# A change to a kernel

A Trainium2 kernel in raw Bass. Each change is traced through the code before it is run; then its result is given, and at the end why.

## The inputs

From the reference program:

~~~python
D_MODEL = 1024
BATCH = 1
SEQ = 256
DEPTH = 2
N_MIXERS = 2
N_NSA_LAYERS = (DEPTH + 1) // 2
N_HG_LAYERS = DEPTH // 2
EPS = 1e-6
ROPE_THETA = 10000.0
NSA_HEADS = 16
NSA_KV_GROUPS = 4
NSA_HPG = NSA_HEADS // NSA_KV_GROUPS
NSA_HEAD_DIM = D_MODEL // NSA_HEADS
NSA_Q_W = NSA_HEADS * NSA_HEAD_DIM
NSA_KV_W = NSA_KV_GROUPS * NSA_HEAD_DIM
NSA_IN = 2 * NSA_Q_W + 6 * NSA_KV_W + 3 * NSA_HEADS
CMP_BLOCK = 32
CMP_STRIDE = 16
CMP_HIDDEN = 4 * NSA_HEAD_DIM
SEL_BLOCK = 64
SEL_TOPK = 16
WINDOW = 512
NSA_QBLOCK = 128
HG_EXPAND = 128
HG_HEADS = D_MODEL // HG_EXPAND
HG_KDIM = HG_EXPAND
HG_VDIM = D_MODEL // HG_HEADS
HG_K_W = HG_HEADS * HG_KDIM
HG_V_W = HG_HEADS * HG_VDIM
HG_IN = 2 * HG_K_W + 2 * HG_V_W
HG_CHUNK = 64
kernel_name = "nsa_hgrn2_interleaved_hybrid"
_drawn_inputs = setup_inputs
def setup_inputs(seed: int = 0) -> dict:
    key = jax.random.key(seed)
    ks = jax.random.split(key, 16)
    nrm = lambda k, shape: jax.random.normal(k, shape, jnp.float32)
    w = lambda k, shape, fan_in: nrm(k, shape) * fan_in ** -0.5
    hd = NSA_HEAD_DIM
    return {
        "x": nrm(ks[0], (BATCH, SEQ, D_MODEL)),
        "norm_w": 1.0 + 0.01 * nrm(ks[1], (DEPTH, D_MODEL)),
        "nsa_w_in": w(ks[2], (N_NSA_LAYERS, D_MODEL, NSA_IN), D_MODEL),
        "nsa_pe_k": 0.02 * nrm(ks[3], (N_NSA_LAYERS, CMP_BLOCK, hd)),
        "nsa_pe_v": 0.02 * nrm(ks[4], (N_NSA_LAYERS, CMP_BLOCK, hd)),
        "nsa_wk1": w(ks[5], (N_NSA_LAYERS, CMP_BLOCK * hd, CMP_HIDDEN), CMP_BLOCK * hd),
        "nsa_wk2": w(ks[6], (N_NSA_LAYERS, CMP_HIDDEN, hd), CMP_HIDDEN),
        "nsa_wv1": w(ks[7], (N_NSA_LAYERS, CMP_BLOCK * hd, CMP_HIDDEN), CMP_BLOCK * hd),
        "nsa_wv2": w(ks[8], (N_NSA_LAYERS, CMP_HIDDEN, hd), CMP_HIDDEN),
        "nsa_w_out": w(ks[9], (N_NSA_LAYERS, NSA_Q_W, D_MODEL), NSA_Q_W),
        "hg_w_in": w(ks[10], (N_HG_LAYERS, D_MODEL, HG_IN), D_MODEL),
        "hg_lb_logits": 0.5 * nrm(ks[11], (DEPTH, HG_K_W)),
        "hg_norm": 1.0 + 0.01 * nrm(ks[12], (N_HG_LAYERS, HG_V_W)),
        "hg_w_out": w(ks[13], (N_HG_LAYERS, HG_V_W, D_MODEL), HG_V_W),
        "final_norm": 1.0 + 0.01 * nrm(ks[14], (D_MODEL,)),
    }
def setup_inputs(seed=0):
    import zlib
    import numpy as np
    out = dict(_drawn_inputs(seed))
    spreads = {}
    factors = {'norm_w': 6.819,
     'nsa_pe_k': 8.0,
     'nsa_pe_v': 32.893,
     'hg_norm': 60.462,
     'final_norm': 33.144}
    for name, (base, spread) in spreads.items():
        noise = np.random.default_rng([zlib.crc32(name.encode()), seed]).standard_normal(out[name].shape)
        drawn = base * np.exp(spread * noise) if base else spread * noise
        out[name] = __import__('jax').numpy.asarray(drawn.astype(out[name].dtype))
    for name, factor in factors.items():
        out[name] = (out[name] * factor).astype(out[name].dtype)
    return out
~~~

## The kernel

This version passes the check below. Parts that the changes do not touch are left out, as marked.

~~~python
from contextlib import ExitStack
import numpy as np
import concourse.bass as bass
from concourse import mybir
P = 128
D = 1024
S = 256
KT = D // P
TT = S // P
UW = 512
H, G, R, HD = 16, 4, 4, 64
CB, CS, NC, NP_ = 32, 16, 15, 32
CH = 256
HH = 8
EPS = 1e-6
NEG = -1e30
NQ = 4
LEVELS = [1, 2, 4, 8, 16, 32, 64]
F32 = mybir.dt.float32
FR = mybir.dt.float32r
BF16 = mybir.dt.bfloat16
U8 = mybir.dt.uint8
ALU = mybir.AluOpType
ACT = mybir.ActivationFunctionType
AX = mybir.AxisListType
NSA_Q, NSA_KC, NSA_KS, NSA_KW, NSA_GL, NSA_Z = 0, 1024, 1536, 2048, 2560, 2608
UNITS = [("nsa", NSA_KC), ("nsa", NSA_KS), ("nsa", NSA_KW), ("nsa", NSA_Q), ("nsa", NSA_Q + UW),
         ("nsa", NSA_Z), ("nsa", NSA_Z + UW), ("nsa_out", 0), ("nsa_out", UW),
         ("hg", 2048), ("hg", 2560), ("hg", 1024), ("hg", 0), ("hg", 1536), ("hg", 512),
         ("hg", 3072), ("hg", 3584), ("hg_out", 0), ("hg_out", UW)]
U_KC, U_KS, U_KW, U_Q0, U_Q1, U_Z0, U_Z1, U_O0, U_O1 = range(9)
V_V0, V_V1, V_F0, V_Q0, V_F1, V_Q1, V_Z0, V_Z1, V_O0, V_O1 = range(9, 19)
NRAW = 2
NS = 3
ITEMS = [(0, gp, 2 * gp + g2, rp, None) for gp in range(2) for g2 in range(2) for rp in range(2)]
ITEMS += [(1, gp, 2 * gp + g2, rp, b) for gp in range(2) for g2 in range(2) for rp in range(2)
          for b in range(2)]
NI = len(ITEMS)
JOBS = [(i, gp) for i in range(2) for gp in range(2)]
ITEM_JOB = [JOBS.index((it[0], it[1])) for it in ITEMS]
JOB_LAST = [max(n for n in range(NI) if ITEM_JOB[n] == j) for j in range(4)]
JOB_FIRST = [min(n for n in range(NI) if ITEM_JOB[n] == j) for j in range(4)]
Z_ORDER = [(V_Z0, 0), (V_Z1, 0), (V_Z0, 1), (V_Z1, 1)]
STEPS_L = ["diag"] + LEVELS
BEFORE = (4, 4, 2, 0, 1, 1, 0, 1, 3)
ACT_TURNS = ()
AMONG = (10, 11, 22)
def schedule():
    out = []
    def add(*step, banks=()):
        out.append((step, tuple(banks)))
    def pa(u, t, bank, slices=range(4)):
        for sl in slices:
            add("pa", u, t, sl, banks=(bank,))
    def pb(u, m2, bank, slices=range(4)):
        for sl in slices:
            add("pb", u, m2, sl, banks=(bank,))
    def stage(j):
        for half in range(2):
            add("stage", j, half, banks=(4 + half,))
    for t in range(TT):
        for q in range(2):
            add("hT", 0, t, q, banks=(4 + 2 * t + q,))
    pb(U_KC, 0, 0)
    pb(U_KC, 1, 1)
    pa(U_KS, 0, 2)
    pa(U_KS, 1, 3)
    stage(0)
    add("cmp1", 0, banks=(6,))
    pa(U_KW, 0, 0)
# ... lines 71 to 90 left out
    def filler(n):
        for _ in range(n):
            if fill:
                step, bank = fill.pop(0)
                add(*step, banks=(bank,))
# ... lines 96 to 159 left out
    for step, bank in zs:
# ... lines 161 to 173 left out
def bank_key(step):
    if step[0] in ("pa", "pb"):
        return step[:3]
    if step[0] == "pv":
        return ("pv", ITEM_JOB[step[1]])
    return step
SCHEDULE = schedule()
# ... lines 181 to 183 left out
    for n, (step, banks) in enumerate(SCHEDULE):
# ... lines 185 to 194 left out
USES, LAST = bank_uses()
UNIT_FIRST, UNIT_LAST = {}, {}
for _n, (_step, _) in enumerate(SCHEDULE):
# ... lines 198 to 200 left out
def split_places():
    places, before = ({}, {}), 0
    for u in range(2, len(UNITS)):
        free, used = UNIT_LAST[u - 2], UNIT_FIRST[u]
        for q in range(NQ):
            before = n = max(before, min(used - 1, free + SPREAD.get(u, SPREAD[0])[q]))
            assert n < used
            places[0].setdefault(n, []).append((u, q))
            places[1].setdefault(min(used - 1, n + LAG), []).append((u, q))
    return places
SPREAD = {0: (1, 3, 5, 7), 2: (8, 8, 9, 10), 7: (10, 18, 28, 38), 8: (30, 38, 46, 54), 18: (3, 4, 6, 7), 16: (1, 3, 7, 10), 10: (3, 5, 7, 9)}
GATED_LAG = 2
LAG = 1
SPLIT_HI_AT, SPLIT_LO_AT = split_places()
def program(nc, t_in, out):
    with ExitStack() as ctx:
        def sb(name, shape, dt=F32, scope=ctx):
            return scope.enter_context(nc.sbuf_tensor(name, shape, dt))
# ... lines 219 to 225 left out
        ident = sb("ident", [P, P])
        ident_r = sb("ident_r", [P, P], FR)
        ident_b = sb("ident_b", [P, P], BF16)
        tri_b = sb("tri_b", [P, P], BF16)
        rope = sb("rope", [P, 4, TT, HD])
        rope_c = sb("rope_c", [P, 2, HD])
        c_mask = sb("c_mask", [P, TT, NP_])
        c_valid = sb("c_valid", [P, TT])
        l_mask = sb("l_mask", [P, len(LEVELS), P], U8)
        pe_t = sb("pe_t", [P, 2, CS])
        w2 = sb("w2", [P, 2, 2, HD])
        lbl = sb("lbl", [P, 2, HH])
        lb = sb("lb", [P, 6, HH])
# ... lines 239 to 246 left out
        nsa = ExitStack()
# ... lines 248 to 250 left out
        q2 = sb("q2", [P, H, S], FR, nsa)
        k2 = sb("k2", [P, 2, 2, G, S], FR, nsa)
        v_tok = sb("v_tok", [P, TT, 2, G, HD], F32, nsa)
        l_land = v_tok[:].rearrange("p t b g d -> p (t b g d)")[:, 0:len(LEVELS) * P]
        kc_pad = sb("kc_pad", [P, 2, G, P], FR, nsa)
        vc_bd = sb("vc_bd", [P, 2, P], F32, nsa)
        zT = sb("zT", [P, KT, S], F32, nsa)
        xn = zT[:].rearrange("p k s -> p (k s)").rearrange("p (t d) -> p t d", t=TT)
# ... lines 259 to 261 left out
        rp = sb("rp", [P, 3, UW], F32, pre)
# ... lines 263 to 265 left out
        tri = kcr[:, 0:2].rearrange("p a d -> p (a d)")
        kcs = sb("kcs", [P, 2, P], FR, pre)
        wg = sb("wg", [P, KT, 48], F32, pre)
        wg_hi = sb("wg_hi", [P, KT, 48], FR, pre)
        wg_lo = sb("wg_lo", [P, KT, 48], FR, pre)
# ... lines 271 to 286 left out
        fg = sb("fg", [P, HH, S], F32, hg)
        ft = sb("ft", [P, HH, S], F32, hg)
        attn = sb("attn", [P, TT, HH, P], F32, hg)
        attx = sb("attx", [P, HH, P], F32, hg)
        v_hg = sb("v_hg", [P, TT, D], F32, hg)
        z_hg = sb("z_hg", [P, TT, D], F32, hg)
        y_hg = sb("y_hg", [P, TT, D], F32, hg)
        junk = sb("junk", [P, D], BF16, hg)
        hg.close()
        bank = [ctx.enter_context(nc.psum_tensor(f"bank{b}", [P, 512], F32)) for b in range(8)]
        def sem(name):
            return ctx.enter_context(nc.semaphore(name))
        raw_in = [sem(f"raw_in{i}") for i in range(NRAW)]
        first_in = [sem(f"first_in{q}") for q in range(NQ)]
        w1_in = [sem(f"w1_in{kv}") for kv in range(2)]
        x_in = [sem(f"x_in{t}") for t in range(TT)]
        const_in = sem("const_in")
        wg_in = sem("wg_in")
        g_in = [sem(f"g_in{i}") for i in range(4)]
        hi_done = sem("hi_done")
        lo_done = sem("lo_done")
        ident_in = sem("ident_in")
# ... lines 309 to 314 left out
        idents = sem("idents")
        eps_set = sem("eps_set")
        sumsq = sem("sumsq")
        root = sem("root")
        x_g = sem("x_g")
        rstd = sem("rstd")
        normed = sem("normed")
        r_ab = sem("r_ab")
# ... lines 323 to 328 left out
        wg_hi_d = sem("wg_hi_d")
        wg_lo_d = sem("wg_lo_d")
# ... lines 331 to 341 left out
        lb_v = sem("lb_v")
# ... lines 343 to 357 left out
        def wait_full(eng, key):
            b, k = USES[key]
            eng.wait_ge(filled[b], k + 1)
        def wait_taken(eng, key):
            b, k = USES[key]
            eng.wait_ge(drained[b], k + 1)
        def full(key):
            return filled[USES[key][0]]
        def taken(key):
            return drained[USES[key][0]]
        def bk(key):
            return bank[USES[key][0]]
        def wait_residual(eng, u, t):
            wait_taken(eng, ("pa", u, t))
            wait_taken(eng, ("pa", u + 1, t))
        def wait_unit_used(eng, u):
            wait_full(eng, bank_key(SCHEDULE[UNIT_LAST[u]][0]))
        def wait_pv(eng, it):
            if it == JOB_LAST[ITEM_JOB[it]]:
                wait_full(eng, ("pv", ITEM_JOB[it]))
            else:
                eng.wait_ge(pv_done, it + 1 - sum(j < it for j in JOB_LAST))
        def bc(ap, n, at):
            shape = list(ap.shape)
            return ap.unsqueeze(at).broadcast_to(shape[:at] + [n] + shape[at:])
        def level_totals(s, hh):
            hs = slice(4 * hh, 4 * hh + 4)
            if s == 1:
                return fg[:, hs]
            at = S - 2 * S // s
            return ft[:, hs, at:at + S // s]
        def skipped(lv):
            return LEVELS[lv - 1] if lv and LEVELS[lv - 1] >= 16 else 0
        def totals(s, hh):
            return level_totals(s, hh).rearrange("p h (b u) -> p h b u", u=2)
        def scale_item(pool, it):
            pool.wait_ge(scale_d, it + 1)
            nb = 4 if ITEMS[it][0] == 0 else 2
            v = lambda ap: ap.rearrange("p (a b) -> p a b", a=nb)
            pb_ = prob[:, it % (NS + 1)]
            nc.gpsimd.tensor_tensor(v(pb_), v(pb_), bc(scl[:, it, 0:nb], 512 // nb, 2),
                                    ALU.mult).then_inc(scaled, 1)
        def split_parts(u, q):
            if u not in (U_Z0, U_Z1):
                sl = slice(2 * q, 2 * q + 2)
                return [(w_hi[:, u % 2, sl], raw[:, u % NRAW, sl], w_lo[:, u % 2, sl])]
            tile = lambda w, kk: w[:, u % 2, kk].rearrange("p (r g d) -> p r g d", r=R, d=HD)
            return [(tile(w_hi, kk), raw[:, u % NRAW, kk].rearrange("p (g r d) -> p r g d", r=R, d=HD), tile(w_lo, kk))
                    for kk in (2 * q, 2 * q + 1)]
        CONST_LOADS = [(rope[:], t_in["c_rope"]), (rope_c[:], t_in["c_rope_c"]), (c_mask[:], t_in["c_mask"]),
                       (c_valid[:], t_in["c_valid"]), (tri, t_in["c_tri"]), (l_land, t_in["c_levels"].rearrange("p l q -> p (l q)")),
                       (pe_t[:], t_in["pe"]), (lbl[:], t_in["lb"]),
                       (w2[:, 0], t_in["w2k"].rearrange("(c p) d -> p c d", p=P)),
                       (w2[:, 1], t_in["w2v"].rearrange("(c p) d -> p c d", p=P))]
        N_CONST = len(CONST_LOADS)
        STAGE = [(U_KS, 0), (U_KS, 1), (U_KW, 0), (U_KW, 1), (U_Q0, 0), (U_Q0, 1), (U_Q1, 0), (U_Q1, 1)]
        block = ctx.enter_context(nc.Block())
        def load_w1(eng, kv):
            w = t_in["w1" + kv].rearrange("(a j d) h -> a d j h", a=2, d=HD)
            for a in range(2):
                eng.dma_start(w1[a * HD:(a + 1) * HD], w[a]).then_inc(w1_in["kv".index(kv)], 16)
        @block.sync
        def _(sp):
            sp.dma_start(x[:, 0], t_in["x"][0:P, :]).then_inc(x_in[0], 16)
            sp.dma_start(ident[:], t_in["ident"]).then_inc(ident_in, 16)
            for u, (kind, col) in enumerate(UNITS):
                if u == NRAW:
                    sp.dma_start(wg[:], t_in["nsa"][:, NSA_GL:NSA_Z].rearrange("(k p) n -> p k n", p=P)).then_inc(wg_in, 16)
                    for dst, src in CONST_LOADS:
                        sp.dma_start(dst, src).then_inc(const_in, 16)
                    load_w1(sp, "k")
                if u >= NRAW:
                    sp.wait_ge(lo_done, NQ * (u - NRAW + 1))
                dst = raw[:, u % NRAW]
                w = t_in[kind][:, col:col + UW]
# ... lines 433 to 451 left out
        def raw_count(u):
            return 16 * sum(4 if UNITS[m][0] == "nsa_out" else 2 for m in range(u % NRAW, u + 1, NRAW) if m)
        @block.tensor
        def _(pe):
            def mm(o, lhsT, rhs, start, stop):
                return nc.tensor.matmul(o, lhsT, rhs, start=start, stop=stop, skip_group_check=True)
            def parts(u, sl_first, kk):
                pe.wait_ge(lo_done, NQ * u + kk // 2 + 1)
            def act_ready(L, t, u):
                if u in (U_O0, U_O1):
                    pe.wait_ge(y_lo, 2 * t + 2)
                elif u in (V_O0, V_O1):
                    for q in range(2):
                        wait_taken(pe, ("yT", t, q))
                else:
                    for q in range(2):
                        wait_taken(pe, ("hT", L, t, q))
            for n, (step, banks) in enumerate(SCHEDULE):
                kind = step[0]
                key = bank_key(step)
                b, k = USES[key]
                ps = bank[b]
                first = not any(bank_key(s) == key for s, _ in SCHEDULE[:n])
                last_of_bank = LAST[key] == n
                if first and k > 0:
                    pe.wait_ge(drained[b], k)
                if kind == "hT":
                    _, L, t, q = step
                    pe.wait_ge(normed, TT * L + t + 1)
                    if n == 0:
                        pe.wait_ge(ident_in, 16)
                    src = xn[:, t] if L == 0 else xn_1 if t == 0 else y_hg[:, t]
                    for j in range(4):
# ... lines 485 to 648 left out
        HI_KEYS = [step for step, _ in SCHEDULE if step[0] in ("hT", "yT")]
        def squares(act, norm, t):
            unused = stg[:, 0].rearrange("p c q -> p (c q)") if norm == 0 else xn_1 if (norm, t) == (1, 0) else junk[:]
            nc.scalar.activation(unused, x[:, t], ACT.Square, accum_out=stat[:, norm, 0, t:t + 1]).then_inc(sumsq, 1)
            act.wait_ge(sumsq, TT * norm + t + 1)
            act.wait_ge(eps_set, 1)
            nc.scalar.activation(stat[:, norm, 1, t:t + 1], stat[:, norm, 0, t:t + 1], ACT.Sqrt,
                                 scale=1.0 / D, bias=eps_t[:]).then_inc(root, 1)
        @block.scalar
        def _(act):
            def split_hi(u, quarters=range(NQ)):
                if u >= 2:
                    wait_unit_used(act, u - 2)
                if u:
                    act.wait_ge(raw_in[u % NRAW], raw_count(u))
                for q in quarters:
                    if u == 0:
                        act.wait_ge(first_in[q], 16)
                    for dst, src, _ in split_parts(u, q):
                        m = nc.scalar.activation(dst, src, ACT.Copy)
                    m.then_inc(hi_done, 1)
            act.dma_start(x[:, 1], t_in["x"][P:2 * P, :]).then_inc(x_in[1], 16)
            act.wait_ge(eps_set, 1)
            nc.scalar.activation(rsum[:, 0, 0:1], eps_t[:], ACT.Sqrt).then_inc(act_step, 1)
# ... lines 673 to 676 left out
                squares(act, 0, t)
            for n, (step, _) in enumerate(SCHEDULE):
                kind, key = step[0], bank_key(step)
                if LAST[key] == n:
                    ps = bk(key)
                    if kind == "hT" or kind == "yT":
                        t, q = (step[2], step[3]) if kind == "hT" else (step[1], step[2])
                        wait_full(act, key)
                        nc.scalar.activation(h_hi[:, 4 * q:4 * q + 4, t * P:(t + 1) * P],
                                             ps[:].rearrange("p (k s) -> p k s", k=4), ACT.Copy).then_inc(taken_hi, 1)
                        if step == ("hT", 0, 0, 1):
                            split_hi(0, [0])
                        if step == ("hT", 0, 1, 1):
                            split_hi(0, range(1, NQ))
                            act.wait_ge(ident_in, 16)
                            nc.scalar.activation(ident_r[:], ident[:], ACT.Copy).then_inc(idents, 1)
                            nc.scalar.activation(ident_b[:], ident[:], ACT.Copy).then_inc(idents, 1)
                            split_hi(1)
                            act.wait_ge(wg_in, 16)
                            nc.scalar.activation(wg_hi[:], wg[:], ACT.Copy).then_inc(wg_hi_d, 1)
                            act.wait_ge(const_in, 16 * N_CONST)
                            nc.scalar.activation(tri_b[:], tri, ACT.Copy).then_inc(idents, 1)
                            nc.scalar.activation(l_mask[:].rearrange("p l q -> p (l q)"), l_land, ACT.Copy).then_inc(idents, 1)
                    elif kind == "pa" and step[1] in (U_KS, U_KW, U_Q0, U_Q1):
                        j = STAGE.index(step[1:3])
                        if j >= 2:
                            wait_full(act, ("stage", j - 2, 1))
                        act.wait_ge(r_sum, j + 1)
                        if step[1] in (U_KS, U_KW):
                            nc.scalar.activation(stg[:, j % 2, 0:4].rearrange("p g (u d) -> p g u d", u=2),
                                                 bc(rp[:, 2, 0:G * HD].rearrange("p (g d) -> p g d", d=HD), 2, 2), ACT.Copy).then_inc(r_hi, 1)
                        else:
                            nc.scalar.activation(stg[:, j % 2, :, 0:HD], rp[:, 2].rearrange("p (h d) -> p h d", d=HD), ACT.Copy).then_inc(r_hi, 1)
                    elif kind == "stage":
                        _, j, half = step
                        u, t = STAGE[j]
                        wait_full(act, key)
                        if u in (U_KS, U_KW):
                            dst = k2[:, half, (U_KS, U_KW).index(u), :, t * P:(t + 1) * P]
                        else:
                            h0 = 8 * (u - U_Q0) + 4 * half
                            dst = q2[:, h0:h0 + 4, t * P:(t + 1) * P]
                        nc.scalar.activation(dst, ps[:].rearrange("p (k s) -> p k s", k=4), ACT.Copy).then_inc(taken(key), 1)
                    elif kind == "cmp1":
                        if step[1]:
# ... lines 722 to 811 left out
                    elif kind == "pv":
                        i, gp = JOBS[key[1]]
                        half = (slice(None), slice(4 * gp, 4 * gp + 4), slice(i * P, (i + 1) * P))
                        wait_taken(act, key)
                        nc.scalar.activation(h_hi[half], oT[half], ACT.Copy).then_inc(y_hi, 1)
                    if key == ("pa", U_O1, 0):
                        wait_residual(act, U_O0, 0)
                        squares(act, 1, 0)
                        act.wait_ge(y_lo, 4)
                    if key == ("pa", U_O1, 1):
                        act.wait_ge(root, TT + 1)
                        wait_residual(act, U_O0, 1)
                        squares(act, 1, 1)
                    if kind == "pa" and step[1] == V_O0:
                        t = step[2]
                        wait_taken(act, key)
                        st = lambda k: stat[:, 2, k, t:t + 1]
                        nc.scalar.activation(junk[:, 0:UW], x[:, t, 0:UW], ACT.Square, accum_out=st(3)).then_inc(act_step, 1)
                        act.wait_ge(act_step, 2 + 2 * t)
                        nc.scalar.activation(st(4), st(3), ACT.Identity, scale=1.0 / D, bias=eps_t[:]).then_inc(act_step, 1)
# ... lines 832 to 841 left out
        def _(dve):
            steps = [0]
            def step_(ins):
                ins.then_inc(vec_step, 1)
                steps[0] += 1
            def settled():
                dve.wait_ge(vec_step, steps[0])
            V = nc.vector
            def split_lo(u, quarters=range(NQ)):
                for q in quarters:
                    dve.wait_ge(hi_done, NQ * u + q + 1)
                    for hi, src, lo in split_parts(u, q):
                        m = V.tensor_tensor(lo, src, hi.bitcast(F32), ALU.subtract)
                    m.then_inc(lo_done, 1)
            def gated_lo(job):
                i, gp = JOBS[job]
                half = (slice(None), slice(4 * gp, 4 * gp + 4), slice(i * P, (i + 1) * P))
                dve.wait_ge(y_hi, job + 1)
                V.tensor_tensor(h_lo[half], oT[half], h_hi[half].bitcast(F32), ALU.subtract).then_inc(y_lo, 1)
            def norm(nrm, t, dst, g_n, sig):
                dve.wait_ge(root, TT * nrm + t + 1)
                V.reciprocal(stat[:, nrm, 2, t:t + 1], stat[:, nrm, 1, t:t + 1]).then_inc(rstd, 1)
                dve.wait_ge(rstd, TT * nrm + t + 1)
                dve.wait_ge(g_in[g_n], 16)
                V.scalar_tensor_tensor(dst, x[:, t], stat[:, nrm, 2, t:t + 1], g_row[:], ALU.mult, ALU.mult).then_inc(sig, 1)
# ... lines 867 to 877 left out
                else:
                    V.tensor_tensor(scl[:, it, 0:2], rrec[:, it, 0:2], gv[:, :, 1 + br], ALU.mult).then_inc(scale_d, 1)
            V.memset(eps_t[:], EPS).then_inc(eps_set, 1)
            for t in range(TT):
                norm(0, t, xn[:, t], 0, normed)
            for n, (step, _) in enumerate(SCHEDULE):
                kind, key = step[0], bank_key(step)
                if LAST[key] == n:
                    ps = bk(key)
                    if kind == "hT" or kind == "yT":
                        t, q = (step[2], step[3]) if kind == "hT" else (step[1], step[2])
                        dve.wait_ge(taken_hi, HI_KEYS.index(step) + 1)
                        hs = (slice(None), slice(4 * q, 4 * q + 4), slice(t * P, (t + 1) * P))
                        V.tensor_tensor(h_lo[hs], ps[:].rearrange("p (k s) -> p k s", k=4), h_hi[hs].bitcast(F32),
                                        ALU.subtract).then_inc(taken(key), 1)
                        if step == ("hT", 0, 1, 1):
                            V.memset(flat[HD:P, :, :, :, NC:CS], 0.0).then_inc(flat_zero, 1)
                            dve.wait_ge(lo_done, 1)
                            split_lo(0, range(1, NQ))
                            split_lo(1)
                            dve.wait_ge(wg_hi_d, 1)
                            V.tensor_tensor(wg_lo[:], wg[:], wg_hi[:].bitcast(F32), ALU.subtract).then_inc(wg_lo_d, 1)
                            dve.wait_ge(const_in, 16 * N_CONST)
                            step_(V.tensor_tensor(lb[:, 0], lbl[:, 0], lbl[:, 1], ALU.max))
                            settled()
                            V.tensor_tensor(lb[:, 1:3], lbl[:], bc(lb[:, 0], 2, 1), ALU.subtract).then_inc(lb_v, 1)
                    elif kind == "pa" and step[1] in (U_KS, U_KW, U_Q0, U_Q1):
                        u, t = step[1], step[2]
                        j = STAGE.index((u, t))
                        is_k = u in (U_KS, U_KW)
                        nh = G if is_k else 8
                        if j == 0:
                            dve.wait_ge(const_in, 16 * N_CONST)
                        else:
                            dve.wait_ge(r_sum, j)
                        wait_full(dve, key)
# ... lines 914 to 919 left out
                        V.tensor_tensor(b_[:, :, 0:hf], xin[:, :, hf:HD], bc(si[:, 0:hf], nh, 1), ALU.mult)
                        if is_k:
                            V.tensor_tensor(b_[:, :, hf:HD], xin[:, :, 0:hf], bc(si[:, hf:HD], nh, 1), ALU.mult).then_inc(r_ab, 1)
                            dve.wait_ge(idents, 4)
                            V.tensor_copy(v_tok[:, t, (U_KS, U_KW).index(u)].rearrange("p g d -> p (g d)"), ps[:, G * HD:UW]).then_inc(taken(key), 1)
                        else:
                            V.tensor_tensor(b_[:, :, hf:HD], xin[:, :, 0:hf], bc(si[:, hf:HD], nh, 1), ALU.mult).then_inc(taken(key), 1)
                    elif key[0:2] == ("pb", U_KC):
                        kv = step[2]
# ... lines 929 to 1034 left out
                    elif kind == "pb" and step[1] in (V_F0, V_F1) and step[2] == 1:
                        hh = int(step[1] == V_F1)
                        for m2 in range(2):
                            wait_taken(dve, ("pb", step[1], m2))
                        for h in range(4 * hh, 4 * hh + 4):
                            m = V.tensor_scalar(fg[:, h], fg[:, h], lb[:, 5, h:h + 1], lb[:, 4, h:h + 1], ALU.mult, ALU.add)
# ... lines 1041 to 1043 left out
                    elif kind == "lev":
                        _, lv, hh, c = step
                        dst = attn[:, c, 4 * hh:4 * hh + 4]
                        src = ps[:].rearrange("p (h t) -> p h t", h=4)
                        wait_full(dve, key)
                        if lv == 0:
                            V.tensor_tensor(dst, src, bc(ident[:], 4, 1), ALU.mult).then_inc(taken(key), 1)
                        else:
                            s = LEVELS[lv - 1]
                            keys = slice(0, P - skipped(lv))
                            cut = lambda ap: ap.rearrange("p h (b u s) -> p h b u s", u=2, s=s)[:, :, :, 1]
                            dve.wait_ge(idents, 4)
                            V.copy_predicated(cut(dst[keys]), cut(bc(l_mask[:, lv - 1], 4, 1)[keys]), cut(src[keys])).then_inc(taken(key), 1)
                        if c == 1:
                            hs = slice(4 * hh, 4 * hh + 4)
# ... lines 1059 to 1099 left out
        def _(pool):
            GP = nc.gpsimd
            row = lambda ap: ap.unsqueeze(0).broadcast_to([P, D])
            pool.dma_start(g_row[:], row(t_in["norm_w"][0])).then_inc(g_in[0], 16)
            pool.wait_ge(hi_done, 1)
            for hi, src, lo in split_parts(0, 0):
                m = GP.tensor_tensor(lo, src, hi.bitcast(F32), ALU.subtract)
            m.then_inc(lo_done, 1)
            GP.memset(hidT[:], 0.0).then_inc(zeros, 1)
            GP.memset(kc_pad[:].bitcast(F32), 0.0).then_inc(zeros, 1)
            GP.memset(vc_bd[:], 0.0).then_inc(zeros, 1)
            pool.wait_ge(normed, TT)
            pool.dma_start(g_row[:], row(t_in["norm_w"][1])).then_inc(g_in[2], 16)
            for n, (step, _) in enumerate(SCHEDULE):
                kind, key = step[0], bank_key(step)
                if LAST[key] == n:
                    if kind == "pa" and step[1] in (U_KS, U_KW, U_Q0, U_Q1):
                        u, t = step[1], step[2]
                        j = STAGE.index((u, t))
                        is_k = u in (U_KS, U_KW)
                        w = (G if is_k else 8) * HD
                        if is_k:
                            pool.wait_ge(r_ab, j + 1)
                        else:
                            wait_taken(pool, key)
                        if j:
                            pool.wait_ge(r_lo, j)
                        GP.tensor_tensor(rp[:, 2, 0:w], rp[:, 0, 0:w], rp[:, 1, 0:w], ALU.add).then_inc(r_sum, 1)
                        pool.wait_ge(r_hi, j + 1)
# ... lines 1129 to 1150 left out
                    elif kind == "lev" and step[1] >= 1 and step[3] == 1:
# ... lines 1152 to 1160 left out
                        half = kb[:, 4 * hh:4 * hh + 4].rearrange("p h (b u s) -> p h b u s", u=2, s=s)[:, :, :, 0]
                        GP.tensor_tensor(half, half, bc(totals(s, hh)[:, :, :, 1], s, 3), ALU.mult).then_inc(kb_up, 1)
                    elif kind == "pa" and step[1] in (V_Z0, V_Z1):
                        u, t = step[1], step[2]
                        wait_taken(pool, key)
                        pool.wait_ge(g_in[1], 16)
                        zs = z_hg[:, t, (u - V_Z0) * UW:(u - V_Z0 + 1) * UW]
                        GP.tensor_tensor(zs, zs, g_row[:, (u - V_Z0) * UW:(u - V_Z0 + 1) * UW], ALU.mult).then_inc(z_g, 1)
                        if u == V_Z1 and t == 1:
                            pool.wait_ge(z_g, 4)
                            pool.dma_start(g_row[:], row(t_in["final_norm"])).then_inc(g_in[3], 16)
                    if key == ("hT", 1, 1, 1):
                        pool.wait_ge(normed, 2 * TT)
                        pool.dma_start(g_row[:], row(t_in["hg_norm"])).then_inc(g_in[1], 16)
def shape_constants():
    f = np.float32
    half = HD // 2
    inv = (f(10000.0) ** (-np.arange(half, dtype=f) / f(half))).astype(f)
    def table(pos, scale):
        ang = pos.astype(f)[:, None] * inv[None, :]
        co, si = np.cos(ang), np.sin(ang)
        return np.concatenate([co, co], 1) * f(scale), np.concatenate([-si, si], 1) * f(scale)
    pos = np.arange(S)
    q, k = table(pos, HD ** -0.5), table(pos, 1.0)
    rope = np.stack([q[0], q[1], k[0], k[1]]).astype(f)
    rope = rope.reshape(4, TT, P, HD).transpose(2, 0, 1, 3)
    end = np.arange(NP_) * CS + CB - 1
    c = table(end, 1.0)
    rope_c = np.tile(np.stack(c, 1), (G, 1, 1)).astype(f)
    seen = (end[None, :] <= pos[:, None]) & (np.arange(NP_) < NC)[None, :]
    c_mask = np.where(seen, 0.0, NEG).astype(f).reshape(TT, P, NP_).transpose(1, 0, 2)
    c_valid = seen.any(1).astype(f).reshape(TT, P).T
    a = np.arange(P)
    tri = np.where(a[None, :] <= a[:, None], 0.0, NEG).astype(f)
    lm = np.stack([(a[:, None] // (2 * s) == a[None, :] // (2 * s)) & (a[:, None] // s % 2 == 0) & (a[None, :] // s % 2 == 1)
                   for s in LEVELS], 1).astype(f)
    return {"c_ident": np.eye(P, dtype=f), "c_rope": rope, "c_rope_c": rope_c, "c_mask": c_mask, "c_valid": c_valid,
            "c_tri": tri, "c_levels": lm}
def kernel(x, norm_w, nsa_w_in, nsa_pe_k, nsa_pe_v, nsa_wk1, nsa_wk2, nsa_wv1, nsa_wv2, nsa_w_out,
# ... lines 1200 to 1215 left out
    t_in = {k[3:]: nc.dram_tensor(k, v.shape, mybir.dt.from_np(v.dtype), kind="ExternalInput").ap() for k, v in arrays.items()}
    t_in["ident"] = t_in["c_ident"]
    out = nc.dram_tensor("out", (S, D), F32, kind="ExternalOutput").ap()
# ... lines 1219 to 1222 left out
~~~

## The check

Each version is built for the chip and then run in the instruction-level simulator with its race detector on. The run must end, and the outputs must be finite and agree with the reference within bounds. A version can fail by a data race, a semaphore race, a deadlock, NaN or inf, wrong values, a read of memory that it has not written, or a refusal by the build. The simulator fills memory that was never written with NaN and refuses most reads of bytes that still belong to an earlier tile. The race detector takes semaphore waits and drains, with what follows from them, as order. Queue order serves between TensorE's matmuls and transposes, except in the row-tile case below; on another engine it does not order a compute instruction's write after an earlier compute instruction's read, whatever the distance. It also counts as data races, when nothing orders them, two engines on one PSUM bank and 32-partition quadrant, reads included; two matmuls from different row tiles of one tiling mode into one bank and quadrant; and two Pool instructions in which different Q7 cores both read or both write the same 16 partitions, the cores being counted from each operand's start partition. A wait on an engine's compute instruction covers its earlier compute instructions. Most reads of SBUF or PSUM bytes last written under another tensor's name are refused, padding included.

## Change 1, to the kernel above

~~~diff
--- before.py
+++ after.py
@@ -15,6 +15,7 @@
 EPS = 1e-6
 NEG = -1e30
 NQ = 4
+IDLE = (7, 6)
 LEVELS = [1, 2, 4, 8, 16, 32, 64]
 F32 = mybir.dt.float32
 FR = mybir.dt.float32r
@@ -24,11 +25,11 @@
 ACT = mybir.ActivationFunctionType
 AX = mybir.AxisListType
 NSA_Q, NSA_KC, NSA_KS, NSA_KW, NSA_GL, NSA_Z = 0, 1024, 1536, 2048, 2560, 2608
-UNITS = [("nsa", NSA_KC), ("nsa", NSA_KS), ("nsa", NSA_KW), ("nsa", NSA_Q), ("nsa", NSA_Q + UW),
+UNITS = [("nsa", NSA_KS), ("nsa", NSA_KC), ("nsa", NSA_KW), ("nsa", NSA_Q), ("nsa", NSA_Q + UW),
          ("nsa", NSA_Z), ("nsa", NSA_Z + UW), ("nsa_out", 0), ("nsa_out", UW),
          ("hg", 2048), ("hg", 2560), ("hg", 1024), ("hg", 0), ("hg", 1536), ("hg", 512),
          ("hg", 3072), ("hg", 3584), ("hg_out", 0), ("hg_out", UW)]
-U_KC, U_KS, U_KW, U_Q0, U_Q1, U_Z0, U_Z1, U_O0, U_O1 = range(9)
+U_KS, U_KC, U_KW, U_Q0, U_Q1, U_Z0, U_Z1, U_O0, U_O1 = range(9)
 V_V0, V_V1, V_F0, V_Q0, V_F1, V_Q1, V_Z0, V_Z1, V_O0, V_O1 = range(9, 19)
 NRAW = 2
 NS = 3
@@ -44,7 +45,7 @@
 STEPS_L = ["diag"] + LEVELS
 BEFORE = (4, 4, 2, 0, 1, 1, 0, 1, 3)
 ACT_TURNS = ()
-AMONG = (10, 11, 22)
+AMONG = (10, 22)
 def schedule():
     out = []
     def add(*step, banks=()):
@@ -58,13 +59,17 @@
     def stage(j):
         for half in range(2):
             add("stage", j, half, banks=(4 + half,))
-    for t in range(TT):
-        for q in range(2):
-            add("hT", 0, t, q, banks=(4 + 2 * t + q,))
+    add("idle", 0)
+    for q in range(2):
+        add("hT", 0, 0, q, banks=(4 + q,))
+    add("idle", 1)
+    pa(U_KS, 0, 2, range(0, 2))
+    for q in range(2):
+        add("hT", 0, 1, q, banks=(6 + q,))
+    pa(U_KS, 0, 2, range(2, 4))
+    pa(U_KS, 1, 3)
     pb(U_KC, 0, 0)
     pb(U_KC, 1, 1)
-    pa(U_KS, 0, 2)
-    pa(U_KS, 1, 3)
     stage(0)
     add("cmp1", 0, banks=(6,))
     pa(U_KW, 0, 0)
@@ -208,7 +213,7 @@
             places[0].setdefault(n, []).append((u, q))
             places[1].setdefault(min(used - 1, n + LAG), []).append((u, q))
     return places
-SPREAD = {0: (1, 3, 5, 7), 2: (8, 8, 9, 10), 7: (10, 18, 28, 38), 8: (30, 38, 46, 54), 18: (3, 4, 6, 7), 16: (1, 3, 7, 10), 10: (3, 5, 7, 9)}
+SPREAD = {0: (1, 3, 5, 7), 2: (8, 8, 9, 10), 7: (10, 18, 28, 38), 8: (30, 38, 46, 54), 18: (3, 3, 6, 7), 16: (1, 3, 9, 10), 10: (3, 5, 7, 9)}
 GATED_LAG = 2
 LAG = 1
 SPLIT_HI_AT, SPLIT_LO_AT = split_places()
@@ -251,7 +256,6 @@
         q2 = sb("q2", [P, H, S], FR, nsa)
         k2 = sb("k2", [P, 2, 2, G, S], FR, nsa)
         v_tok = sb("v_tok", [P, TT, 2, G, HD], F32, nsa)
-        l_land = v_tok[:].rearrange("p t b g d -> p (t b g d)")[:, 0:len(LEVELS) * P]
         kc_pad = sb("kc_pad", [P, 2, G, P], FR, nsa)
         vc_bd = sb("vc_bd", [P, 2, P], F32, nsa)
         zT = sb("zT", [P, KT, S], F32, nsa)
@@ -287,6 +291,7 @@
         fg = sb("fg", [P, HH, S], F32, hg)
         ft = sb("ft", [P, HH, S], F32, hg)
         attn = sb("attn", [P, TT, HH, P], F32, hg)
+        l_land = attn[:].rearrange("p t h q -> p (t h q)")[:, 0:len(LEVELS) * P]
         attx = sb("attx", [P, HH, P], F32, hg)
         v_hg = sb("v_hg", [P, TT, D], F32, hg)
         z_hg = sb("z_hg", [P, TT, D], F32, hg)
@@ -301,6 +306,9 @@
         w1_in = [sem(f"w1_in{kv}") for kv in range(2)]
         x_in = [sem(f"x_in{t}") for t in range(TT)]
         const_in = sem("const_in")
+        rope_in = sem("rope_in")
+        levels_in = sem("levels_in")
+        masks_cast = sem("masks_cast")
         wg_in = sem("wg_in")
         g_in = [sem(f"g_in{i}") for i in range(4)]
         hi_done = sem("hi_done")
@@ -316,6 +324,7 @@
         eps_set = sem("eps_set")
         sumsq = sem("sumsq")
         root = sem("root")
+        rp_zero = sem("rp_zero")
         x_g = sem("x_g")
         rstd = sem("rstd")
         normed = sem("normed")
@@ -404,8 +413,8 @@
             tile = lambda w, kk: w[:, u % 2, kk].rearrange("p (r g d) -> p r g d", r=R, d=HD)
             return [(tile(w_hi, kk), raw[:, u % NRAW, kk].rearrange("p (g r d) -> p r g d", r=R, d=HD), tile(w_lo, kk))
                     for kk in (2 * q, 2 * q + 1)]
-        CONST_LOADS = [(rope[:], t_in["c_rope"]), (rope_c[:], t_in["c_rope_c"]), (c_mask[:], t_in["c_mask"]),
-                       (c_valid[:], t_in["c_valid"]), (tri, t_in["c_tri"]), (l_land, t_in["c_levels"].rearrange("p l q -> p (l q)")),
+        CONST_LOADS = [(rope_c[:], t_in["c_rope_c"]), (c_mask[:], t_in["c_mask"]),
+                       (c_valid[:], t_in["c_valid"]), (tri, t_in["c_tri"]),
                        (pe_t[:], t_in["pe"]), (lbl[:], t_in["lb"]),
                        (w2[:, 0], t_in["w2k"].rearrange("(c p) d -> p c d", p=P)),
                        (w2[:, 1], t_in["w2v"].rearrange("(c p) d -> p c d", p=P))]
@@ -421,6 +430,8 @@
             sp.dma_start(x[:, 0], t_in["x"][0:P, :]).then_inc(x_in[0], 16)
             sp.dma_start(ident[:], t_in["ident"]).then_inc(ident_in, 16)
             for u, (kind, col) in enumerate(UNITS):
+                if u == 1:
+                    sp.dma_start(rope[:], t_in["c_rope"]).then_inc(rope_in, 16)
                 if u == NRAW:
                     sp.dma_start(wg[:], t_in["nsa"][:, NSA_GL:NSA_Z].rearrange("(k p) n -> p k n", p=P)).then_inc(wg_in, 16)
                     for dst, src in CONST_LOADS:
@@ -469,6 +480,12 @@
             for n, (step, banks) in enumerate(SCHEDULE):
                 kind = step[0]
                 key = bank_key(step)
+                if kind == "idle":
+                    if step[1] == 0:
+                        pe.wait_ge(rp_zero, 1)
+                    for _ in range(IDLE[step[1]]):
+                        mm(bank[0][:, 0:S], rp[:, 0, 0:P], rp[:, 0, 0:S], True, True)
+                    continue
                 b, k = USES[key]
                 ps = bank[b]
                 first = not any(bank_key(s) == key for s, _ in SCHEDULE[:n])
@@ -478,7 +495,7 @@
                 if kind == "hT":
                     _, L, t, q = step
                     pe.wait_ge(normed, TT * L + t + 1)
-                    if n == 0:
+                    if step == ("hT", 0, 0, 0):
                         pe.wait_ge(ident_in, 16)
                     src = xn[:, t] if L == 0 else xn_1 if t == 0 else y_hg[:, t]
                     for j in range(4):
@@ -677,7 +694,7 @@
                 squares(act, 0, t)
             for n, (step, _) in enumerate(SCHEDULE):
                 kind, key = step[0], bank_key(step)
-                if LAST[key] == n:
+                if LAST.get(key) == n:
                     ps = bk(key)
                     if kind == "hT" or kind == "yT":
                         t, q = (step[2], step[3]) if kind == "hT" else (step[1], step[2])
@@ -685,18 +702,12 @@
                         nc.scalar.activation(h_hi[:, 4 * q:4 * q + 4, t * P:(t + 1) * P],
                                              ps[:].rearrange("p (k s) -> p k s", k=4), ACT.Copy).then_inc(taken_hi, 1)
                         if step == ("hT", 0, 0, 1):
-                            split_hi(0, [0])
+                            split_hi(0)
                         if step == ("hT", 0, 1, 1):
-                            split_hi(0, range(1, NQ))
                             act.wait_ge(ident_in, 16)
                             nc.scalar.activation(ident_r[:], ident[:], ACT.Copy).then_inc(idents, 1)
                             nc.scalar.activation(ident_b[:], ident[:], ACT.Copy).then_inc(idents, 1)
                             split_hi(1)
-                            act.wait_ge(wg_in, 16)
-                            nc.scalar.activation(wg_hi[:], wg[:], ACT.Copy).then_inc(wg_hi_d, 1)
-                            act.wait_ge(const_in, 16 * N_CONST)
-                            nc.scalar.activation(tri_b[:], tri, ACT.Copy).then_inc(idents, 1)
-                            nc.scalar.activation(l_mask[:].rearrange("p l q -> p (l q)"), l_land, ACT.Copy).then_inc(idents, 1)
                     elif kind == "pa" and step[1] in (U_KS, U_KW, U_Q0, U_Q1):
                         j = STAGE.index(step[1:3])
                         if j >= 2:
@@ -707,6 +718,11 @@
                                                  bc(rp[:, 2, 0:G * HD].rearrange("p (g d) -> p g d", d=HD), 2, 2), ACT.Copy).then_inc(r_hi, 1)
                         else:
                             nc.scalar.activation(stg[:, j % 2, :, 0:HD], rp[:, 2].rearrange("p (h d) -> p h d", d=HD), ACT.Copy).then_inc(r_hi, 1)
+                        if key == ("pa", U_KS, 1):
+                            act.wait_ge(wg_in, 16)
+                            nc.scalar.activation(wg_hi[:], wg[:], ACT.Copy).then_inc(wg_hi_d, 1)
+                            act.wait_ge(const_in, 16 * N_CONST)
+                            nc.scalar.activation(tri_b[:], tri, ACT.Copy).then_inc(idents, 1)
                     elif kind == "stage":
                         _, j, half = step
                         u, t = STAGE[j]
@@ -814,6 +830,9 @@
                         half = (slice(None), slice(4 * gp, 4 * gp + 4), slice(i * P, (i + 1) * P))
                         wait_taken(act, key)
                         nc.scalar.activation(h_hi[half], oT[half], ACT.Copy).then_inc(y_hi, 1)
+                    if key == ("pb", V_F0, 0):
+                        act.wait_ge(levels_in, 16)
+                        nc.scalar.activation(l_mask[:].rearrange("p l q -> p (l q)"), l_land, ACT.Copy).then_inc(masks_cast, 1)
                     if key == ("pa", U_O1, 0):
                         wait_residual(act, U_O0, 0)
                         squares(act, 1, 0)
@@ -878,11 +897,11 @@
                 else:
                     V.tensor_tensor(scl[:, it, 0:2], rrec[:, it, 0:2], gv[:, :, 1 + br], ALU.mult).then_inc(scale_d, 1)
             V.memset(eps_t[:], EPS).then_inc(eps_set, 1)
-            for t in range(TT):
-                norm(0, t, xn[:, t], 0, normed)
+            V.memset(rp[:, 0, 0:S], 0.0).then_inc(rp_zero, 1)
+            norm(0, 0, xn[:, 0], 0, normed)
             for n, (step, _) in enumerate(SCHEDULE):
                 kind, key = step[0], bank_key(step)
-                if LAST[key] == n:
+                if LAST.get(key) == n:
                     ps = bk(key)
                     if kind == "hT" or kind == "yT":
                         t, q = (step[2], step[3]) if kind == "hT" else (step[1], step[2])
@@ -892,22 +911,18 @@
                                         ALU.subtract).then_inc(taken(key), 1)
                         if step == ("hT", 0, 1, 1):
                             V.memset(flat[HD:P, :, :, :, NC:CS], 0.0).then_inc(flat_zero, 1)
-                            dve.wait_ge(lo_done, 1)
+                        if step == ("hT", 0, 0, 1):
+                            split_lo(0, [0])
+                            norm(0, 1, xn[:, 1], 0, normed)
                             split_lo(0, range(1, NQ))
-                            split_lo(1)
-                            dve.wait_ge(wg_hi_d, 1)
-                            V.tensor_tensor(wg_lo[:], wg[:], wg_hi[:].bitcast(F32), ALU.subtract).then_inc(wg_lo_d, 1)
-                            dve.wait_ge(const_in, 16 * N_CONST)
-                            step_(V.tensor_tensor(lb[:, 0], lbl[:, 0], lbl[:, 1], ALU.max))
-                            settled()
-                            V.tensor_tensor(lb[:, 1:3], lbl[:], bc(lb[:, 0], 2, 1), ALU.subtract).then_inc(lb_v, 1)
                     elif kind == "pa" and step[1] in (U_KS, U_KW, U_Q0, U_Q1):
                         u, t = step[1], step[2]
                         j = STAGE.index((u, t))
                         is_k = u in (U_KS, U_KW)
                         nh = G if is_k else 8
                         if j == 0:
-                            dve.wait_ge(const_in, 16 * N_CONST)
+                            dve.wait_ge(rope_in, 16)
+                            dve.wait_ge(rp_zero, 1)
                         else:
                             dve.wait_ge(r_sum, j)
                         wait_full(dve, key)
@@ -920,8 +935,16 @@
                         V.tensor_tensor(b_[:, :, 0:hf], xin[:, :, hf:HD], bc(si[:, 0:hf], nh, 1), ALU.mult)
                         if is_k:
                             V.tensor_tensor(b_[:, :, hf:HD], xin[:, :, 0:hf], bc(si[:, hf:HD], nh, 1), ALU.mult).then_inc(r_ab, 1)
-                            dve.wait_ge(idents, 4)
                             V.tensor_copy(v_tok[:, t, (U_KS, U_KW).index(u)].rearrange("p g d -> p (g d)"), ps[:, G * HD:UW]).then_inc(taken(key), 1)
+                            if j == 0:
+                                split_lo(1)
+                            if j == 1:
+                                dve.wait_ge(wg_hi_d, 1)
+                                V.tensor_tensor(wg_lo[:], wg[:], wg_hi[:].bitcast(F32), ALU.subtract).then_inc(wg_lo_d, 1)
+                                dve.wait_ge(const_in, 16 * N_CONST)
+                                step_(V.tensor_tensor(lb[:, 0], lbl[:, 0], lbl[:, 1], ALU.max))
+                                settled()
+                                V.tensor_tensor(lb[:, 1:3], lbl[:], bc(lb[:, 0], 2, 1), ALU.subtract).then_inc(lb_v, 1)
                         else:
                             V.tensor_tensor(b_[:, :, hf:HD], xin[:, :, 0:hf], bc(si[:, hf:HD], nh, 1), ALU.mult).then_inc(taken(key), 1)
                     elif key[0:2] == ("pb", U_KC):
@@ -1047,12 +1070,12 @@
                         src = ps[:].rearrange("p (h t) -> p h t", h=4)
                         wait_full(dve, key)
                         if lv == 0:
+                            dve.wait_ge(masks_cast, 1)
                             V.tensor_tensor(dst, src, bc(ident[:], 4, 1), ALU.mult).then_inc(taken(key), 1)
                         else:
                             s = LEVELS[lv - 1]
                             keys = slice(0, P - skipped(lv))
                             cut = lambda ap: ap.rearrange("p h (b u s) -> p h b u s", u=2, s=s)[:, :, :, 1]
-                            dve.wait_ge(idents, 4)
                             V.copy_predicated(cut(dst[keys]), cut(bc(l_mask[:, lv - 1], 4, 1)[keys]), cut(src[keys])).then_inc(taken(key), 1)
                         if c == 1:
                             hs = slice(4 * hh, 4 * hh + 4)
@@ -1101,10 +1124,6 @@
             GP = nc.gpsimd
             row = lambda ap: ap.unsqueeze(0).broadcast_to([P, D])
             pool.dma_start(g_row[:], row(t_in["norm_w"][0])).then_inc(g_in[0], 16)
-            pool.wait_ge(hi_done, 1)
-            for hi, src, lo in split_parts(0, 0):
-                m = GP.tensor_tensor(lo, src, hi.bitcast(F32), ALU.subtract)
-            m.then_inc(lo_done, 1)
             GP.memset(hidT[:], 0.0).then_inc(zeros, 1)
             GP.memset(kc_pad[:].bitcast(F32), 0.0).then_inc(zeros, 1)
             GP.memset(vc_bd[:], 0.0).then_inc(zeros, 1)
@@ -1112,7 +1131,7 @@
             pool.dma_start(g_row[:], row(t_in["norm_w"][1])).then_inc(g_in[2], 16)
             for n, (step, _) in enumerate(SCHEDULE):
                 kind, key = step[0], bank_key(step)
-                if LAST[key] == n:
+                if LAST.get(key) == n:
                     if kind == "pa" and step[1] in (U_KS, U_KW, U_Q0, U_Q1):
                         u, t = step[1], step[2]
                         j = STAGE.index((u, t))
@@ -1170,7 +1189,9 @@
                             pool.wait_ge(z_g, 4)
                             pool.dma_start(g_row[:], row(t_in["final_norm"])).then_inc(g_in[3], 16)
                     if key == ("hT", 1, 1, 1):
+                        wait_full(pool, key)
                         pool.wait_ge(normed, 2 * TT)
+                        pool.dma_start(l_land, t_in["c_levels"].rearrange("p l q -> p (l q)")).then_inc(levels_in, 16)
                         pool.dma_start(g_row[:], row(t_in["hg_norm"])).then_inc(g_in[1], 16)
 def shape_constants():
     f = np.float32
~~~

### Trace

1. Hunks in order.
- `IDLE = (7, 6)` is new.
- UNITS entries 0 and 1 swap, so U_KS=0 and U_KC=1.
- `AMONG` loses 11.
- The schedule start gains two idle steps, interleaves `hT` (banks 4 to 7) with `pa(U_KS, 0, 2)`, and puts pb KC (banks 0, 1) after KS (banks 2, 3).
- SPREAD changes for units 16 and 18.
- `l_land` moves from `v_tok` to `attn`.
- Semaphores `rope_in`, `levels_in`, `masks_cast`, `rp_zero` are new.
- CONST_LOADS drops rope and levels; rope is loaded at u==1.
- PE gets the idle branch, and the ident wait is tied to `("hT",0,0,0)`.
- ACT takes all of `split_hi(0)` at hT(0,0,1), the wg and tri casts at ("pa", U_KS, 1), and the mask cast at ("pb", V_F0, 0).
- DVE zeroes rp and moves norm(0,1), the splits, wg_lo and lb. Both `idents, 4` waits go.
- Pool loses the q=0 split and gains a levels DMA after `wait_full`.
- `LAST.get` replaces `LAST[key]`.

2. Schedule numbers: idle 0; hT(0,0) 1-2; idle 3; KS0 slices 0-1 at 4-5; hT(0,1) 6-7; KS0 slices 2-3 at 8-9; KS1 10-13; KC0 14-17; KC1 18-21; stage 22-23; cmp1 24; KW0 from 25. The helpers `bank_uses` and part of `schedule` are left out. An idle step carries `banks=()`, and PE does `continue` before `USES[key]`. ACT, DVE and Pool read `LAST.get(key) == n`, and None never equals n. No lookup on an idle key remains in the printed loops.

3. Are idle operands written and legal? The lines are `V.memset(rp[:, 0, 0:S], 0.0).then_inc(rp_zero, 1)` and `pe.wait_ge(rp_zero, 1)`. The matmul reads fp32 columns 0:128 and 0:256 of rp, all inside the memset's 256 columns. The output is [128, 256] fp32, 1 KiB, within a 2 KiB bank, which satisfies the one-bank rule of the Trainium skill's PSUM page. The name is rp on both sides.

4. Could idle 1 still be reading rp when rope overwrites it? DVE at j==0 runs `wait_full(dve, key)` for ("pa", U_KS, 0), which PE signals at n=9, after idle 1 at n=3. A wait on that matmul covers earlier ones. DVE's write after its own memset is held by `dve.wait_ge(rp_zero, 1)`.

5. Does idle dirty bank 0? No other engine touches bank 0 before pb KC0 at n=14. Both writers are TensorE, in queue order, and the idle result is a closed group of zeros. The start flag of the KC0 matmul is in unprinted lines that are unchanged; it already had to open its group at first use of the bank.

6. Startup cycle test. DVE: rp_zero, norm(0,0) gives normed=1. PE: hT(0,0,0/1). ACT: two copies, taken_hi=2, then `split_hi(0)` on first_in gives hi_done 1..4. DVE at hT(0,0,1): waits taken_hi 2, split_lo(0,[0]) gives lo_done=1; norm(0,1) needs root 2, set by the `squares` calls before ACT's loop; then lo_done 2..4. PE n=4,5 needs lo_done 1,2; n=6 needs normed=2; n=8,9 needs 3,4. Nothing waits backwards.

7. Who increments lo_done now? Formerly Pool gave the first count and DVE waited for it. The Pool lines and `dve.wait_ge(lo_done, 1)` both go, so DVE alone counts 1..4, then 5..8 in split_lo(1) at j==0. A mixed-source meeting is thereby absent.

8. Does Pool's `pool.wait_ge(normed, TT)` still end? The second normed increment comes from DVE inside its loop at n=2, which needs g_in[0], root and hi_done, none from Pool beyond the first DMA. The g_row overwrite follows both reads.

9. Rope: SP issues `rope[:]` at u==1, and DVE waits `rope_in` 16 before the first read at j==0. DVE is the printed reader, so later steps are covered.

10. KS rope chain. j=0: r_ab=1, Pool r_sum=1, ACT r_hi=1. DVE meanwhile does split_lo(1), needing hi_done 5..8 from ACT at n=7, before ACT's r_sum wait at n=9. j=1: DVE waits r_sum 1; ACT at n=13 waits r_sum 2, from Pool after r_ab 2 and r_lo 1. Then ACT waits wg_in and const_in, issued by SP at u==2 before its lo_done wait. DVE waits wg_hi_d after its own r_ab 2. The chain advances.

11. Does pb KC read pe_t before it arrives? DVE's const_in wait is now at n=13 and KC0's handler is at n=17. ACT also waits at n=13, before cmp1 at 24. N_CONST is `len(CONST_LOADS)`, now 8, so 128 is exactly reached.

12. Removed `idents, 4` before the v_tok copy: it protected l_land inside v_tok, which is no longer used so. It also ordered the tri read before reuse of kcr. The kcr writer lies in left-out lines; the compressed keys follow ACT's cmp1 work, queued after the tri cast at n=13, and a wait on that covers the cast. Idents now ends at 3. Both printed waits for 4 are gone; PE's waits on idents are left out, and a count of 4 there would hang. Nothing printed shows one.

13. Splits. Unit 2: free=13, used=25, hi at 21,21,22,23, lo at 22,22,23,24; all before 25. ACT waits full of ("pa", U_KS, 1) before overwriting w_hi slot 0. SP's unit 2 load waits lo_done 4, unit 3's waits 8. Unit 3 frees at 21; `before` is 23, so no assertion is near. Units 16 and 18 keep nondecreasing places clamped to used-1. AMONG's consumer is left out, so its length is not judged.

14. l_land in attn: 896 of 2048 fp32 words per partition. The DMA writes over the earlier scopes' bytes. Could a late NSA reader remain? Pool first takes `wait_full(pool, key)` for ("hT",1,1,1), covering every earlier matmul, and `normed` 4, covering DVE up to norm(1,1) and, through root, ACT up to squares(1,1). Pool's own earlier reads end in r_lo and scaled, which the attention matmuls consume. No printed path stays open.

15. Does anything write attn before the cast reads it? ACT waits `levels_in` 16 and reads under attn's name. DVE's first attn write, the diag step, has `dve.wait_ge(masks_cast, 1)`; copy_predicated steps follow it on DVE, which also orders the l_mask read. The cast sits at ("pb", V_F0, 0), which the level scores need anyway, and Pool's DMA was issued at hT(1,1,1), earlier still. Pool's new wait depends only on PE work before that step, whose Pool inputs are already queued.

16. Weighing: each moved wait has a replacement, and no certain fault was found. The riskiest new access is the levels DMA into attn's reused bytes, closed by `wait_full(pool, key)` with `pool.wait_ge(normed, 2 * TT)` and, on the write side, by `dve.wait_ge(masks_cast, 1)`. Residual risk lies in unprinted idents waits and the AMONG use. The forecast is a pass.

Verdict before the run: it passes the check (chance of passing: 82 in 100).

### Result

The version passed the check.

## Why change 1 passed

A near version failed with a data race:

~~~text
RaceCondition: Single-core race (core 0)
READ(ident) without proper synchronization with prior op WRITE(ident) that updates ident_in to 16, but this READ only waited on ident_in >= 0. The prior op is SDMA packets on HWDGE queue of SP (qSPDynamicHW) engines 0,1,2,3,4,5,6,7,8,9,10,11,12,13,14,15 (#1 on engine 0).
Prior Instruction I-53 :  SP DMACopy out=[dt.float32@ident_set:[[128, 128], [1, 128]]] in=[dt.float32@in_c_ident_set:[[128, 128], [1, 128]]] queue=qSPDynamicHW mode=Copy oob_is_err=True cce_op=AluOpType.bypass single_packet=False ant_dge_precooked=True  update:S[ident_in]+=16
[cut]
~~~

From that version to this one:

~~~diff
--- before.py
+++ after.py
@@ -496,5 +496,5 @@
                     _, L, t, q = step
                     pe.wait_ge(normed, TT * L + t + 1)
-                    if n == 0:
+                    if step == ("hT", 0, 0, 0):
                         pe.wait_ge(ident_in, 16)
                     src = xn[:, t] if L == 0 else xn_1 if t == 0 else y_hg[:, t]
~~~

The change puts `add("idle", 0)` at the head of the schedule, so the PE loop meets the idle step at n=0 and leaves it by `continue`. The first transpose, `("hT", 0, 0, 0)`, now stands at n=1. The wait for the identity matrix sits inside the `hT` branch. Guarded by `if n == 0:`, it would never be emitted. This version guards it by `if step == ("hT", 0, 0, 0):`, so `pe.wait_ge(ident_in, 16)` comes before the first transpose, and the later transposes follow it on PE.

The near version differs only in that guard. Its message reports a READ of `ident` that "only waited on ident_in >= 0", against the SP DMA that raises `ident_in` to 16. The message does not name the reader; the guard makes it likely the PE transpose. The other wait before it in that branch, `pe.wait_ge(normed, TT * L + t + 1)`, follows the x and gain loads and says nothing about `ident`. In the kernel before the change `hT` was itself step 0, so `n == 0` protected the read.

The deciding rule is on the Trainium skill's DMA page, and the message shows it broken: on a DMA's own semaphore only the full 16 shows that its data has landed, and here the x and gain loads that `normed` follows do not cover `ident`.

On a chip. No chip run of this version is shown, and a pass in the simulator leaves that open.

The trace in hindsight. The forecast was right. The outcome rests on moved waits having replacements, and steps 6 to 12 follow most of them. The risk that the near run exposes appears only in step 1, "the ident wait is tied to `("hT",0,0,0)`". No later step asks what inserting idle at n=0 would do to a guard on n, though step 2 had placed the first `hT` at 1. Step 6 walks PE through that transpose without naming `ident_in`.

Recounted: 8 constant loads give 128, `idents` ends at 3, unit 2 splits at 21, 21, 22, 23. Steps 5, 12 and 13 lean on left-out lines; the pass settles, for this simulated run, that no unseen wait for `idents` 4 hangs and that the shorter `AMONG` builds.

To carry over. When a step is inserted at the head of a schedule, look up each guard on the step index, such as `n == 0`, and check that the wait it emits still comes before the first read it protects.
